# A change to a kernel

A Trainium2 kernel in Tile. Each change is traced through the code before it is run; then its result is given, and at the end why.

## The inputs

From the reference program:

~~~python
D_MODEL = 2048
BATCH = 1
SEQ = 1024
DEPTH = 1
ATT_HEAD_DIM = D_MODEL // 16
ATT_HEADS = 8
ATT_KV_HEADS = 2
ATT_WIDTH = ATT_HEADS * ATT_HEAD_DIM
ATT_KV_WIDTH = ATT_KV_HEADS * ATT_HEAD_DIM
WINDOW = 128
ATT_BLOCK = 128
ROPE_THETA = 10000.0
M_HEADS = 4
M_V_DIM = D_MODEL // 8
M_QK_DIM = M_V_DIM // 2
M_WIDTH = M_HEADS * M_V_DIM
M_QK_WIDTH = M_HEADS * M_QK_DIM
M_CHUNK = 64
MIX_WIDTH = ATT_WIDTH + M_WIDTH
IN_SIZES = (ATT_WIDTH, ATT_KV_WIDTH, ATT_KV_WIDTH, M_QK_WIDTH, M_QK_WIDTH, M_WIDTH, M_WIDTH, 4 * M_HEADS)
IN_WIDTH = ATT_WIDTH + 2 * ATT_KV_WIDTH + 2 * M_QK_WIDTH + 2 * M_WIDTH + 4 * M_HEADS
N_EXPERTS = 16
EXPERT_FF = D_MODEL // 2
CAPACITY_FACTOR = 2
EPS = 1e-6
kernel_name = "hymba_style_swa_mlstm_ec_moe_encoder"
_drawn_inputs = setup_inputs
def setup_inputs(seed: int = 0) -> dict:
    key = jax.random.key(seed)
    ks = jax.random.split(key, 16)
    f32 = jnp.float32
    nrm = lambda k, shape, scale: jax.random.normal(k, shape, f32) * scale
    f_bias = jnp.linspace(3.0, 6.0, M_HEADS, dtype=f32)
    gate_noise = nrm(ks[5], (DEPTH, 4, M_HEADS), 0.1)
    b_gates = gate_noise + jnp.stack([jnp.zeros((M_HEADS,), f32), jnp.zeros((M_HEADS,), f32), f_bias, f_bias])[None]
    return {
        "x": nrm(ks[0], (BATCH, SEQ, D_MODEL), 1.0),
        "c": nrm(ks[1], (BATCH, D_MODEL), 1.0),
        "w_ada": nrm(ks[2], (DEPTH, D_MODEL, 6 * D_MODEL), 0.5 * D_MODEL ** -0.5),
        "b_ada": nrm(ks[3], (DEPTH, 6 * D_MODEL), 0.01),
        "w_in": nrm(ks[4], (DEPTH, D_MODEL, IN_WIDTH), D_MODEL ** -0.5),
        "b_gates": b_gates,
        "q_gain": 1.0 + nrm(ks[6], (DEPTH, ATT_HEAD_DIM), 0.1),
        "k_gain": 1.0 + nrm(ks[7], (DEPTH, ATT_HEAD_DIM), 0.1),
        "sink": nrm(ks[8], (DEPTH, ATT_HEADS), 1.0),
        "m_gain": 1.0 + nrm(ks[9], (DEPTH, M_WIDTH), 0.1),
        "w_out": nrm(ks[10], (DEPTH, MIX_WIDTH, D_MODEL), MIX_WIDTH ** -0.5),
        "w_router": nrm(ks[11], (DEPTH, D_MODEL, N_EXPERTS), D_MODEL ** -0.5),
        "w_gate": nrm(ks[12], (DEPTH, N_EXPERTS, D_MODEL, EXPERT_FF), D_MODEL ** -0.5),
        "w_up": nrm(ks[13], (DEPTH, N_EXPERTS, D_MODEL, EXPERT_FF), D_MODEL ** -0.5),
        "w_down": nrm(ks[14], (DEPTH, N_EXPERTS, EXPERT_FF, D_MODEL), EXPERT_FF ** -0.5),
    }
def setup_inputs(seed=0):
    import zlib
    import numpy as np
    out = dict(_drawn_inputs(seed))
    spreads = {}
    factors = {'b_ada': 5.603, 'q_gain': 8.0, 'k_gain': 8.0, 'sink': 8.0, 'm_gain': 4.556}
    for name, (base, spread) in spreads.items():
        noise = np.random.default_rng([zlib.crc32(name.encode()), seed]).standard_normal(out[name].shape)
        drawn = base * np.exp(spread * noise) if base else spread * noise
        out[name] = __import__('jax').numpy.asarray(drawn.astype(out[name].dtype))
    for name, factor in factors.items():
        out[name] = (out[name] * factor).astype(out[name].dtype)
    return out
~~~

## The kernel

This version passes the check below. Parts that the changes do not touch are left out, as marked.

~~~python
import math
from contextlib import ExitStack
import numpy as np
import concourse.bass as bass
import concourse.tile as tile
from concourse import mybir
from concourse._compat import with_exitstack
F32 = mybir.dt.float32
F32R = mybir.dt.float32r
BF = mybir.dt.bfloat16
I32 = mybir.dt.int32
AF = mybir.ActivationFunctionType
OP = mybir.AluOpType
AX = mybir.AxisListType
PSUM = bass.MemoryType.PSUM
D = 2048
S = 1024
DH = 128
KT = D // 128
NT = S // 128
IN_W = 4624
AQ, AK, AV, MQ, MK, MV, MO, MG = 0, 1024, 1280, 1536, 2048, 2560, 3584, 4608
EPS = 1e-6
QSCALE = DH ** -0.5
BIG = 1e30
def _dram(nc, name, shape, dt=F32):
    return nc.dram_tensor(name, shape, dt, kind="Internal").ap()
def view(ap, offset, dims):
    return bass.AP(tensor=ap.tensor, offset=ap.offset + offset, ap=dims)
class Filler:
    def __init__(self):
        self.queue = []
    def add(self, gen):
        self.queue.append(gen)
    def step(self, n=1):
        while n and self.queue:
            try:
                next(self.queue[0])
                n -= 1
            except StopIteration:
                self.queue.pop(0)
    def drain(self):
        while self.queue:
            self.step()
@with_exitstack
def tile_kernel(ctx: ExitStack, tc: tile.TileContext, x, c, w_ada, b_ada, w_in, b_gates, q_gain, k_gain, sink,
# ... lines 47 to 51 left out
    w_ada, w_in, w_out, w_router = (t.rearrange("l a b -> (l a) b") for t in (w_ada, w_in, w_out, w_router))
    w_gate, w_up, w_down = (t.rearrange("l e a b -> (l e) a b") for t in (w_gate, w_up, w_down))
    qT_d = _dram(nc, "qT_d", (8, 128, S))
    kT_d = _dram(nc, "kT_d", (2, 128, S))
    v_d = _dram(nc, "v_d", (2, 128, NT, DH))
# ... lines 57 to 61 left out
    gate_d = _dram(nc, "gate_d", (16, S))
# ... lines 63 to 70 left out
    consts = ctx.enter_context(tc.tile_pool(name="consts", bufs=1))
    wp_cm = tc.tile_pool(name="wp", bufs=3)
    wp = wp_cm.__enter__()
    psA = ctx.enter_context(tc.tile_pool(name="psA", bufs=4, space=PSUM))
    psB = ctx.enter_context(tc.tile_pool(name="psB", bufs=2, space=PSUM))
    def rsqrt(dst, src, tmp):
        nc.vector.reciprocal(tmp, src)
        nc.scalar.activation(dst, tmp, AF.Sqrt)
        nc.vector.tensor_mul(tmp, dst, dst)
        nc.vector.tensor_mul(tmp, tmp, src)
        nc.vector.tensor_scalar(tmp, tmp, -0.5, 1.5, op0=OP.mult, op1=OP.add)
        nc.vector.tensor_mul(dst, dst, tmp)
    def bank(tag="s", pool=None, dt=F32):
        pool = pool or (psA if tag == "acc" else psB)
        return pool.tile([128, 512], dt, name=tag, tag=tag)
    ident = consts.tile([128, 128], F32, name="ident")
    nc.scalar.dma_start(ident, ident_in)
    ones = consts.tile([128, 128], F32, name="ones")
    nc.vector.memset(ones, 1.0)
    cols = consts.tile([128, 106], F32, name="cols")
    b_col = cols[:, 0:96]
    sc1p = consts.tile([128, 16], F32, name="sc1p")
    sh1 = consts.tile([128, 16], F32, name="sh1")
    csil = consts.tile([128, 16], F32, name="csil")
    qg = consts.tile([128, 1], F32, name="qg")
    kg = consts.tile([128, 1], F32, name="kg")
    mean = consts.tile([128, 128], F32, name="mean")
    nc.vector.memset(mean, 1.0 / DH)
    epsc = consts.tile([128, 1], F32, name="epsc")
    nc.vector.memset(epsc, EPS)
    gb = consts.tile([128, 1], F32, name="gb")
# ... lines 102 to 104 left out
    maskA = consts.tile([128, 384], F32, name="maskA")
    nc.scalar.dma_start(maskA, near)
    sinkb = consts.tile([128, 8], F32, name="sinkb")
    nc.scalar.dma_start(sinkb, view(sink, 0, [[0, 128], [1, 8]]))
    with tc.tile_pool(name="init", bufs=1, side="right") as ip:
        craw = ip.tile([128, 16], F32, name="craw")
        nc.scalar.dma_start(craw, view(c, 0, [[16, 128], [1, 16]]))
        ce = ip.tile([128, 16], F32, name="ce")
        nc.scalar.activation(ce, craw, AF.Exp, scale=-1.0)
# ... lines 114 to 116 left out
        rows = ip.tile([106, 128], F32, name="rows")
# ... lines 118 to 125 left out
        nc.vector.tensor_copy(kg, cols[:, 97:98])
    ada_fill, att_fill = Filler(), Filler()
    hp = tc.tile_pool(name="hp", bufs=1)
    hpool = hp.__enter__()
    hh = [hpool.tile([128, 2, S], F32R, name=f"hh{i}") for i in range(8)]
    hl = [hpool.tile([128, 2, S], F32R, name=f"hl{i}") for i in range(8)]
    def ada_unit(pool, u, rows_at_once, eng):
        acc = pool.tile([128, 512], F32, name="ada_acc", bufs=1)
        for j0 in range(0, 16, rows_at_once):
            t = pool.tile([128, rows_at_once, 512], F32, name="ada_w")
# ... lines 136 to 144 left out
        yield acc
    def ada_col(pool, u, dst, bcol, plus, rows_at_once, eng):
        acc = None
        for acc in ada_unit(pool, u, rows_at_once, eng):
            if acc is None:
                yield
        ps = bank("t")
        for b in range(4):
            nc.tensor.matmul(ps[:, b:b + 1], acc[:, b * 128:(b + 1) * 128], ones[:, 0:1], start=True, stop=True)
        nc.vector.scalar_tensor_tensor(dst, ps[:, 0:4], plus, bcol, op0=OP.add, op1=OP.add)
        yield
    def ada_row(pool, u, rows_at_once, eng):
        acc = None
        bias = pool.tile([1, 512], F32, name="ada_b", bufs=1)
        eng.dma_start(bias, b_ada[:, u * 512:(u + 1) * 512])
        for acc in ada_unit(pool, u, rows_at_once, eng):
            if acc is None:
                yield
        ps = bank("t")
        nc.tensor.matmul(ps[0:1], ones[:, 0:1], acc, start=True, stop=True)
        row = pool.tile([1, 512], F32, name="ada_r", bufs=1)
        nc.vector.tensor_add(row, ps[0:1], bias)
        eng.dma_start(view(mod_d, (u - 8) * 512, [[512, 1], [1, 512]]), row)
        yield
    ap_cm = tc.tile_pool(name="adap", bufs=2)
    ap = ap_cm.__enter__()
    bp_cm = tc.tile_pool(name="bias", bufs=1)
    bp = bp_cm.__enter__()
    with tc.tile_pool(name="xp", bufs=1, side="right") as xp:
        def x_pair(g):
            xt = [xp.tile([128, D], F32, name="xt", tag="xt", bufs=3) for _ in range(2)]
            dg = [xp.tile([128, 128], F32, name="dg", tag="dg", bufs=4) for _ in range(2)]
            for i in range(2):
                r = (2 * g + i) * 128
                nc.sync.dma_start(xt[i], x[r:r + 128, :])
                sq = bank("acc")
                ss = xp.tile([128, 8], F32, name="ss", tag="ss", bufs=4)
                for q in range(4):
                    nc.scalar.activation(sq, xt[i][:, q * 512:(q + 1) * 512], AF.Square, accum_out=ss[:, q:q + 1])
                nc.vector.tensor_reduce(ss[:, 4:5], ss[:, 0:4], axis=AX.X, op=OP.add)
                nc.vector.tensor_scalar(ss[:, 5:6], ss[:, 4:5], 1.0 / D, EPS, op0=OP.mult, op1=OP.add)
                rsqrt(ss[:, 6:7], ss[:, 5:6], ss[:, 7:8])
                nc.vector.tensor_scalar(dg[i], ident, ss[:, 6:7], None, op0=OP.mult)
            for kk in range(8):
                ps = bank("s" if kk % 2 else "t")
                for j in range(2):
                    for i in range(2):
                        k = 2 * kk + j
                        nc.tensor.matmul(ps[:, j * 256 + i * 128:j * 256 + (i + 1) * 128],
                                         xt[i][:, k * 128:(k + 1) * 128], dg[i], start=True, stop=True)
                p3 = ps.rearrange("p (j n) -> p j n", j=2)
                dst = hh[kk][:, :, g * 256:(g + 1) * 256]
                nc.scalar.copy(dst, p3)
                nc.vector.tensor_sub(hl[kk][:, :, g * 256:(g + 1) * 256], p3, dst)
        x_pair(0)
        x_pair(1)
        for u in range(4):
            for _ in ada_col(ap, 4 + u, sc1p[:, 4 * u:4 * u + 4], b_col[:, 16 + 4 * u:20 + 4 * u], 1.0, 2, nc.sync):
                pass
            if u < 2:
                x_pair(2 + u)
    gcol = consts.tile([128, 3, 64], F32, name="gcol")
    alb = consts.tile([128, 64], F32, name="alb")
    def gate_prep(pool):
        F, B = slice(0, 32), slice(32, 64)
        def t64(name, n=128, bufs=1):
            return pool.tile([64, n], F32, name=name, tag=name, bufs=bufs)
        gi, gf = t64("gi"), t64("gf")
        for dst, q in ((gi, 0), (gf, 2)):
# ... lines 214 to 216 left out
        nc.scalar.activation(u, u, AF.Exp, scale=-1.0)
# ... lines 218 to 223 left out
        def scan(cur, op):
            s = 1
            while s < 128:
                nxt = t64("gs", bufs=2)
                nc.vector.tensor_tensor(nxt[F, s:], cur[F, s:], cur[F, :128 - s], op)
                nc.vector.tensor_copy(nxt[F, :s], cur[F, :s])
                nc.vector.tensor_tensor(nxt[B, :128 - s], cur[B, :128 - s], cur[B, s:], op)
                nc.vector.tensor_copy(nxt[B, 128 - s:], cur[B, 128 - s:])
                cur, s = nxt, 2 * s
            return cur
# ... lines 234 to 241 left out
        M = scan(cur, OP.max)
# ... lines 243 to 272 left out
        nc.scalar.activation(e, M, AF.Exp, bias=mcol[:, 0:1], scale=-1.0)
        nc.sync.dma_start(e_d, e)
        nc.vector.tensor_add(b, b, M)
        nc.scalar.activation(b, b, AF.Exp, scale=-1.0)
        es = t64("gi")
        nc.scalar.activation(es, a, AF.Exp, bias=mcol[:, 2:3])
        nc.sync.dma_start(alb, view(al_d, 0, [[0, 128], [1, 64]]))
        yield
        ps = bank("t")
# ... lines 282 to 285 left out
    def split(raw, kt, width, scale):
        n = raw.shape[1]
        hi = wp.tile([128, n, width], F32R, name="w_hi", tag="w_hi")
        lo = wp.tile([128, n, width], F32R, name="w_lo", tag="w_lo")
        if scale is None:
            nc.scalar.copy(hi, raw)
            nc.vector.tensor_sub(lo, raw, hi)
            return hi, lo
        for j in range(n):
            s = scale[:, kt + j:kt + j + 1]
            nc.scalar.mul(hi[:, j], raw[:, j, :width], s)
            nc.vector.scalar_tensor_tensor(lo[:, j], raw[:, j, :width], s, hi[:, j], op0=OP.mult, op1=OP.subtract)
        return hi, lo
    def bias_step(accv, raw, kt):
        for j in range(raw.shape[1]):
            s = sh1[:, kt + j:kt + j + 1]
            if kt + j == 0:
                nc.vector.tensor_scalar(accv, raw[:, j], s, None, op0=OP.mult)
            else:
                nc.vector.scalar_tensor_tensor(accv, raw[:, j], s, accv, op0=OP.mult, op1=OP.add)
    def load_w(pool, col0, width, kt, n, name, bufs=None):
        raw = pool.tile([128, n, width], F32, name=name, tag=name, bufs=bufs)
        nc.sync.dma_start(raw, view(w_in, kt * 128 * IN_W + col0, [[IN_W, 128], [128 * IN_W, n], [1, width]]))
        return raw
    def bias_cols(accv, nsub):
        ps = bank("t")
        for sub in range(nsub):
            nc.tensor.matmul(ps[:, sub:sub + 1], accv[:, sub * 128:(sub + 1) * 128], ones[:, 0:1],
                             start=True, stop=True)
        col = bp.tile([128, 2], F32, name="bcol", tag="bcol", bufs=4)
        nc.vector.tensor_copy(col[:, 0:nsub], ps[:, 0:nsub])
        return col
    def mm3(ps, ah, al, bh, bl, start, stop):
        nc.tensor.matmul(ps, ah, bh, start=start, stop=False)
        nc.tensor.matmul(ps, ah, bl, start=False, stop=False)
        nc.tensor.matmul(ps, al, bh, start=False, stop=stop)
    def accv_tile(width):
        t = bp.tile([128, 512], F32, name="accv", tag="accv", bufs=2)
        return t[:, 0:width]
    def block_T(col0, evac, nsub=2, hold=None, tag="acc"):
        accs = [[bank(tag) for _ in range(2)] for _ in range(nsub)]
        accv = accv_tile(nsub * 128)
        raws, col = [], None
        for kk in range(8):
            kt = 2 * kk
            raw = hold(kt) if hold else load_w(wp, col0, 256, kt, 2, "w_raw", bufs=4)
            raws.append(raw)
            hi, lo = split(raw, kt, nsub * 128, sc1p)
            if not hold:
                bias_step(accv, raw, kt)
                if kk == 7:
                    col = bias_cols(accv, nsub)
            for sub in range(nsub):
                for half in range(2):
                    for j in range(2):
                        cs = slice(sub * 128, (sub + 1) * 128)
                        ts = slice(half * 512, (half + 1) * 512)
                        mm3(accs[sub][half], hi[:, j, cs], lo[:, j, cs], hh[kk][:, j, ts], hl[kk][:, j, ts],
                            kt + j == 0, kt + j == KT - 1)
            ada_fill.step()
            att_fill.step()
        def finish_bias():
            for i in range(8):
                bias_step(accv, raws[i], 2 * i)
            return bias_cols(accv, nsub)
        def finish(col):
            for sub in range(nsub):
                evac(sub, accs[sub], col[:, sub:sub + 1])
        if hold:
            return finish_bias, finish
        finish(col)
    def ev_tile():
        return wp.tile([128, 512], F32, name="ev", tag="ev", bufs=2)
    def block_N(col0, dst):
        accv = accv_tile(512)
        brow = bp.tile([128, 512], F32, name="brow", tag="brow", bufs=1)
        for th in range(2):
            accs = [bank("acc") for _ in range(4)]
            for kt in range(KT):
                raw = load_w(wp, col0, 512, kt, 1, "w_raw", bufs=4)
                hi, lo = split(raw, kt, 512, sc1p)
                if th == 0:
                    bias_step(accv, raw, kt)
                    if kt == KT - 1:
                        ps = bank("t")
                        nc.tensor.matmul(ps, ones, accv, start=True, stop=True)
                        nc.scalar.copy(brow, ps)
                for tt in range(4):
                    ts = slice((th * 4 + tt) * 128, (th * 4 + tt + 1) * 128)
                    mm3(accs[tt], hh[kt // 2][:, kt % 2, ts], hl[kt // 2][:, kt % 2, ts], hi[:, 0], lo[:, 0],
                        kt == 0, kt == KT - 1)
                if kt % 2:
                    ada_fill.step()
                    att_fill.step()
            for tt in range(4):
                o = ev_tile()
                nc.vector.tensor_add(o, accs[tt], brow)
                nc.scalar.dma_start(dst(th * 4 + tt), o)
    def halves(fn):
        def evac(sub, accs, col):
            for half in range(2):
                fn(sub, half, accs[half], col)
        return evac
    with tc.tile_pool(name="early", bufs=1, side="right") as ep:
        graw = ep.tile([128, KT, 16], F32, name="graw")
        nc.scalar.dma_start(graw, view(w_in, MG, [[IN_W, 128], [128 * IN_W, KT], [1, 16]]))
        gpad = ep.tile([128, KT, 128], F32, name="gpad")
# ... lines 393 to 395 left out
        rope = {}
        def head_evac(gain, sin_cos, store):
            def evac(sub, half, ps, col):
                rp = rope["pool"]
                cs, sn = rope["cos"], rope["sin"]
                ts = slice(half * 512, (half + 1) * 512)
                y = rp.tile([128, 512], F32, name="y", tag="y", bufs=2)
                sq = rp.tile([128, 512], F32, name="sq", tag="sq", bufs=1)
                nc.scalar.activation(sq, ps, AF.Square, bias=col)
                nc.scalar.activation(y, ps, AF.Identity, bias=col)
                pss = bank("s")
                nc.tensor.matmul(pss, mean, sq, start=True, stop=True)
                r = rp.tile([128, 512], F32, name="r", tag="r", bufs=1)
                v = rp.tile([128, 512], F32, name="v", tag="v", bufs=1)
                nc.scalar.activation(v, pss, AF.Identity, bias=epsc)
                nc.vector.reciprocal(sq, v)
                nc.scalar.activation(r, sq, AF.Sqrt)
                nc.gpsimd.tensor_mul(sq, r, r)
                nc.gpsimd.tensor_mul(sq, sq, v)
                nc.gpsimd.tensor_scalar(sq, sq, -0.5, 1.5, op0=OP.mult, op1=OP.add)
                nc.vector.tensor_mul(r, r, sq)
                nc.vector.scalar_tensor_tensor(y, y, gain, r, op0=OP.mult, op1=OP.mult)
                sw = rp.tile([128, 512], F32, name="sw", tag="sw", bufs=2)
                nc.sync.dma_start(sw[0:64], y[64:128])
                nc.sync.dma_start(sw[64:128], y[0:64])
                a = rp.tile([128, 512], F32, name="a", tag="a", bufs=2)
                nc.gpsimd.tensor_mul(a, y, cs[:, ts])
                nc.vector.tensor_mul(sw, sw, sn[:, ts])
                nc.vector.tensor_add(a, a, sw)
                store(sub, half, ts, a)
            return halves(evac)
        def k_store(sub, half, ts, a):
            nc.sync.dma_start(kT_d[sub, :, ts], a)
        def gate_evac(sub, half, ps, col):
            g = ev_tile()
            nc.scalar.activation(g, ps, AF.Identity, bias=col)
            for q in range(4):
                nc.sync.dma_start(gate_d[4 * q:4 * q + 4, half * 512:(half + 1) * 512], g[32 * q:32 * q + 4])
        k_bias, k_fin = block_T(AK, head_evac(kg, None, k_store),
                                hold=lambda kt: load_w(ep, AK, 256, kt, 2, f"w_hold{kt}"))
        g_bias, g_fin = block_T(0, halves(gate_evac), nsub=1, hold=lambda kt: gpad[:, kt:kt + 2], tag="s")
        for u in range(4):
            for _ in ada_col(ap, u, sh1[:, 4 * u:4 * u + 4], b_col[:, 4 * u:4 * u + 4], 0.0, 2, nc.sync):
                pass
        k_col, g_col = k_bias(), g_bias()
        nc.vector.tensor_add(g_col[:, 0:1], g_col[:, 0:1], gb)
    for u in range(8, 24):
        ada_fill.add(ada_row(ap, u, 2, nc.sync))
    with tc.tile_pool(name="rope", bufs=1, side="right") as rp:
        cosS = rp.tile([128, S], F32, name="cosS")
        nc.scalar.dma_start(cosS, cosT)
        sinS = rp.tile([128, S], F32, name="sinS")
        nc.scalar.dma_start(sinS, sinT)
        rope.update(pool=rp, cos=cosS, sin=sinS)
        k_fin(k_col)
        g_fin(g_col)
        att_fill.add(gate_prep(rp))
        def v_evac(sub, half, ps, col):
            y = rp.tile([128, 512], F32, name="y", tag="y", bufs=2)
            nc.scalar.activation(y, ps, AF.Identity, bias=col)
            pv = bank("s")
            for b in range(4):
                nc.tensor.transpose(pv[:, b * 128:(b + 1) * 128], y[:, b * 128:(b + 1) * 128], ident)
            o = rp.tile([128, 512], F32, name="a", tag="a", bufs=2)
            nc.vector.tensor_copy(o, pv)
            nc.sync.dma_start(v_d[sub, :, half * 4:half * 4 + 4, :], o)
        block_T(AV, halves(v_evac))
        for b in range(4):
            def q_store(sub, half, ts, a, b=b):
                nc.sync.dma_start(qT_d[2 * b + sub, :, ts], a)
            block_T(AQ + 256 * b, head_evac(qg, None, q_store))
    at_cm = tc.tile_pool(name="att", bufs=2, side="right")
    at = at_cm.__enter__()
    def attention():
        for g in range(2):
            kT = at.tile([128, S], F32, name="kT", tag="kT", bufs=1)
            nc.sync.dma_start(kT, kT_d[g])
            vS = at.tile([128, NT, DH], F32, name="vS", tag="vS", bufs=1)
            nc.sync.dma_start(vS, v_d[g])
            for n in range(NT):
                lo, hi = max(n - 1, 0), min(n + 2, NT)
                nk = (hi - lo) * 128
                m0 = (lo - (n - 1)) * 128
                q = at.tile([128, 4, 128], F32, name="q", tag="q")
                nc.sync.dma_start(q, view(qT_d, 4 * g * 128 * S + n * 128, [[S, 128], [128 * S, 4], [1, 128]]))
                yield
                st = at.tile([128, 5, 4], F32, name="st", tag="st")
                P, dg = [], []
                for h in range(4):
                    ps = bank("s")
                    nc.tensor.matmul(ps[:, 0:nk], q[:, h], kT[:, lo * 128:hi * 128], start=True, stop=True)
                    p = at.tile([128, 384], F32, name="P", tag="P", bufs=4)
                    nc.vector.tensor_tensor_reduce(p[:, 0:nk], ps[:, 0:nk], maskA[:, m0:m0 + nk], 1.0,
                                                   sinkb[:, 4 * g + h:4 * g + h + 1], op0=OP.add, op1=OP.max,
                                                   accum_out=st[:, 0, h:h + 1])
                    P.append(p)
                    if h % 2:
                        hs = slice(h - 1, h + 1)
                        nc.vector.tensor_scalar(st[:, 1, hs], st[:, 0, hs], -1.0, None, op0=OP.mult)
                        nc.vector.tensor_sub(st[:, 2, hs], sinkb[:, 4 * g + h - 1:4 * g + h + 1], st[:, 0, hs])
                        nc.scalar.activation(st[:, 2, hs], st[:, 2, hs], AF.Exp)
                        for e in (h - 1, h):
                            nc.scalar.activation(P[e][:, 0:nk], P[e][:, 0:nk], AF.Exp, bias=st[:, 1, e:e + 1],
                                                 accum_out=st[:, 3, e:e + 1])
                        nc.vector.tensor_add(st[:, 3, hs], st[:, 3, hs], st[:, 2, hs])
                        nc.vector.reciprocal(st[:, 4, hs], st[:, 3, hs])
                        for e in (h - 1, h):
                            d = at.tile([128, 128], F32, name="dg", tag="dg", bufs=4)
                            nc.gpsimd.tensor_scalar(d, ident, st[:, 4, e:e + 1], None, op0=OP.mult)
                            dg.append(d)
                        yield
                PT = []
                for b in range(hi - lo):
                    pp = bank("t")
                    for h in range(4):
                        nc.tensor.matmul(pp[:, h * 128:(h + 1) * 128], P[h][:, b * 128:(b + 1) * 128], dg[h],
                                         start=True, stop=True)
                    t = at.tile([128, 512], F32, name="PT", tag="PT", bufs=3)
                    if b == 1:
                        nc.vector.tensor_copy(t, pp)
                    else:
                        nc.scalar.copy(t, pp)
                    PT.append(t)
                    yield
                po = bank("t")
                for b in range(hi - lo):
                    nc.tensor.matmul(po, vS[:, lo + b], PT[b], start=b == 0, stop=b == hi - lo - 1)
                o = at.tile([128, 4, 128], F32, name="ao", tag="ao", bufs=1)
                nc.scalar.copy(o.rearrange("p h t -> p (h t)"), po)
                nc.sync.dma_start(view(mix_d, 4 * g * 128 * S + n * 128, [[S, 128], [128 * S, 4], [1, 128]]), o)
                yield
    att_fill.add(attention())
    for b in range(2):
        def mk_evac(sub, half, ps, col, b=b):
            o = ev_tile()
            nc.scalar.activation(o, ps, AF.Identity, bias=col)
            nc.scalar.dma_start(mkT_d[2 * b + sub, :, half * 512:(half + 1) * 512], o)
        def mq_evac(sub, half, ps, col, b=b):
            o = ev_tile()
            nc.vector.tensor_scalar(o, ps, col, QSCALE, op0=OP.add, op1=OP.mult)
            nc.scalar.dma_start(mqT_d[2 * b + sub, :, half * 512:(half + 1) * 512], o)
        block_T(MK + 256 * b, halves(mk_evac))
        block_T(MQ + 256 * b, halves(mq_evac))
    for b in range(2):
        block_N(MV + 512 * b, lambda t, b=b: mv_d[t * 128:(t + 1) * 128, b * 512:(b + 1) * 512])
    for b in range(4):
        def mo_evac(sub, half, ps, col, b=b):
            if half == 0:
                nc.vector.tensor_scalar(col, col, -1.0, None, op0=OP.mult)
            o = ev_tile()
            nc.scalar.activation(o, ps, AF.Exp, bias=col, scale=-1.0)
            nc.vector.tensor_scalar(o, o, 1.0, None, op0=OP.add)
            nc.vector.reciprocal(o, o)
            nc.scalar.dma_start(smo_d[2 * b + sub, :, half * 512:(half + 1) * 512], o)
        block_T(MO + 256 * b, halves(mo_evac))
# ... lines 551 to 559 left out
    mx_cm = tc.tile_pool(name="mx", bufs=1)
    mx = mx_cm.__enter__()
    def mix_tile(k):
        raw = mx.tile([128, S], F32, name="mxr", tag="mxr", bufs=2)
        nc.sync.dma_start(raw, mix_d[k])
        h = mx.tile([128, S], F32R, name=f"mxh{k % 8}", tag=f"mxh{k % 8}")
        l = mx.tile([128, S], F32R, name=f"mxl{k % 8}", tag=f"mxl{k % 8}")
        nc.scalar.copy(h, raw)
        nc.vector.tensor_sub(l, raw, h)
        return h, l
    def out_block(tg, nb, mixes, k0):
        accs = [bank("acc") for _ in range(4)]
        for k in range(8):
            raw = wp.tile([128, 1, 512], F32, name="w_raw", tag="w_raw", bufs=4)
# ... lines 574 to 583 left out
    def mlstm(ml):
        msk = ml.tile([128, 2, 128], F32, name="msk", tag="msk", bufs=1)
        nc.sync.dma_start(msk, after)
        for h in range(4):
            qT = ml.tile([128, S], F32, name="mqT", tag="mqT")
            nc.sync.dma_start(qT, mqT_d[h])
            kT = ml.tile([128, S], F32, name="mkT", tag="mkT")
            nc.sync.dma_start(kT, mkT_d[h])
            V = ml.tile([128, NT, 257], F32, name="mV", tag="mV")
            nc.sync.dma_start(V[:, :, 0:256], view(mv_d, h * 256, [[1024, 128], [128 * 1024, NT], [1, 256]]))
            nc.gpsimd.memset(V[:, :, 256:257], 1.0)
            E = ml.tile([128, 2, S], F32, name="mE", tag="mE", bufs=2)
            nc.sync.dma_start(E, view(M_d, h * S, [[0, 128], [4 * S, 2], [1, S]]))
            qe = ml.tile([128, 2, S], F32, name="mqe", tag="mqe", bufs=2)
            nc.sync.dma_start(qe, view(e_d, h * S, [[0, 128], [4 * S, 2], [1, S]]))
            smo = ml.tile([128, 2, S], F32, name="msm", tag="msm")
            nc.sync.dma_start(smo, view(smo_d, 2 * h * 128 * S, [[S, 128], [128 * S, 2], [1, S]]))
            ke = ml.tile([128, 2, S], F32, name="mke", tag="mke")
            C = ml.tile([128, 2, NT, 257], F32, name="mC", tag="mC")
            hs = ml.tile([128, NT, 256], F32, name="mh", tag="mh")
            st = ml.tile([128, 8, NT], F32, name="mst", tag="mst", bufs=2)
# ... lines 605 to 644 left out
            for c in range(NT):
# ... lines 646 to 660 left out
                t1 = ml.tile([128, 256], F32, name="mt1", tag="mt1", bufs=2)
# ... lines 662 to 669 left out
            for c in range(0, NT, 2):
                pT = bank("t")
                for i in range(2):
                    dg = ml.tile([128, 128], F32, name="mdg", tag="mdg", bufs=2)
# ... lines 674 to 686 left out
    with tc.tile_pool(name="ml", bufs=1, side="right") as ml:
# ... lines 688 to 705 left out
    rt = ctx.enter_context(tc.tile_pool(name="route", bufs=1, side="right"))
    ew = ctx.enter_context(tc.tile_pool(name="ew", bufs=4, side="right"))
    o3_cm = tc.tile_pool(name="o3", bufs=2, side="right")
    o3 = o3_cm.__enter__()
    wr = rt.tile([128, KT, 16], F32, name="wr")
    nc.sync.dma_start(wr, view(w_router, 0, [[16, 128], [128 * 16, KT], [1, 16]]))
    rows2 = o3.tile([32, 128], F32, name="rows2", bufs=1)
# ... lines 713 to 715 left out
    mcols = rt.tile([128, 32], F32, name="mcols")
    nc.vector.tensor_copy(mcols, pt[:, 0:32])
    pr = o3.tile([128, KT, 16], F32, name="pr", bufs=1)
    nc.vector.tensor_mul(pr, wr, mcols[:, 0:16, None].to_broadcast([128, KT, 16]))
    prs = o3.tile([128, 16], F32, name="prs", bufs=1)
# ... lines 721 to 723 left out
    lbias = rt.tile([128, 16], F32, name="lbias")
# ... lines 725 to 727 left out
    sh2x = rt.tile([128, 16], F32, name="sh2x")
    sc2x = rt.tile([128, 16], F32, name="sc2x")
# ... lines 730 to 732 left out
    g1b = o3.tile([128, D], F32, name="g1b", bufs=1)
    nc.sync.dma_start(g1b, view(mod_d, 0, [[0, 128], [1, D]]))
    g2b = rt.tile([128, D], F32, name="g2b")
    nc.sync.dma_start(g2b, view(mod_d, 3 * D, [[0, 128], [1, D]]))
    lg = rt.tile([128, NT, 16], F32, name="lg")
    ssq = rt.tile([128, NT, 4], F32, name="ssq")
    rs = rt.tile([128, 4, NT], F32, name="rs")
    aff = rt.tile([128, NT, 16], F32, name="aff")
    mixes = [None] * 8
    for tg in range(2):
        for nb in range(4):
# ... lines 744 to 746 left out
            for k, accs in enumerate(out_block(tg, nb, mixes, 8)):
                if k < 4:
                    r = (tg * 4 + k) * 128
                    pa = o3.tile([128, 512], F32, name="pa", bufs=3)
                    nc.sync.dma_start(pa, pa_d[r:r + 128, ns])
                    xr = o3.tile([128, 512], F32, name="xr", bufs=3)
                    nc.sync.dma_start(xr, x[r:r + 128, ns])
                    pre.append((pa, xr))
            for tt in range(4):
# ... lines 756 to 762 left out
                xq = o3.tile([128, 512], F32, name="xq", bufs=1)
# ... lines 764 to 769 left out
                xT = o3.tile([128, 512], F32, name="xT", bufs=2)
# ... lines 771 to 783 left out
        L = lg[:, g]
# ... lines 785 to 797 left out
    info = rt.tile([128, NT, 16, 8], BF, name="info")
    slot = rt.tile([128, NT, 16], F32, name="slot")
    iot = rt.tile([128, 128], F32, name="iot")
    nc.gpsimd.iota(iot, pattern=[[1, 128]], base=0, channel_multiplier=0, allow_small_or_imprecise_dtypes=True)
    with tc.tile_pool(name="top", bufs=1, side="right") as tp:
        affT = [tp.tile([16, S], F32, name=f"affT{i}") for i in range(2)]
# ... lines 804 to 808 left out
        v8 = tp.tile([16, 128], F32, name="v8")
# ... lines 810 to 816 left out
        thr = tp.tile([128, 16], F32, name="thr")
        nc.vector.tensor_copy(thr, pt[:, 0:16])
        ge = tp.tile([128, NT, 2, 16], F32, name="ge")
# ... lines 820 to 822 left out
        geb = tp.tile([128, NT + 1, 2, 16], BF, name="geb")
        nc.vector.tensor_copy(geb[:, 0:NT], ge)
        gx = tp.tile([128, NT + 1, 2, 16], BF, name="gx")
# ... lines 826 to 828 left out
        tri = tp.tile([128, 128], BF, name="tri")
# ... lines 830 to 832 left out
        onb = tp.tile([128, 128], BF, name="onb")
# ... lines 834 to 838 left out
        rk = tp.tile([128, NT + 1, 2, 16], F32, name="rk")
        nc.vector.tensor_scalar(rk, ppv, -1000.0, None, op0=OP.add)
        cg = tp.tile([128, 16], F32, name="cg")
# ... lines 842 to 845 left out
        nc.vector.tensor_scalar(slot, slot, 999.0, None, op0=OP.add)
        rem = tp.tile([128, NT, 16], F32, name="rem")
        src = tp.tile([128, NT, 16], F32, name="src")
        pcol = tp.tile([128, 1], F32, name="pcol")
# ... lines 850 to 854 left out
        for base, v in ((2, aff), (5, src)):
# ... lines 856 to 860 left out
    mo_p = ctx.enter_context(tc.tile_pool(name="moe", bufs=2))
    def prep(e):
        oh = mo_p.tile([128, NT, 128], BF, name="oh")
# ... lines 864 to 868 left out
        mt = mo_p.tile([128, 12], F32, name="mt")
        nc.vector.tensor_copy(mt[:, 0:8], pm[:, 0:8])
        nc.vector.tensor_scalar(mt[:, 8:9], mt[:, 0:1], 128.0, None, op0=OP.mult)
        idx = mo_p.tile([128, 1], I32, name="idx")
# ... lines 873 to 877 left out
        dg = mo_p.tile([128, 128], F32, name="edg")
        nc.vector.tensor_scalar(dg, ident, mt[:, 10:11], None, op0=OP.mult)
        xg = mo_p.tile([128, D], F32, name="xg")
# ... lines 881 to 883 left out
    def tokens_T(p):
        xh = mo_p.tile([128, KT, 128], F32R, name="xh", bufs=1)
        xl = mo_p.tile([128, KT, 128], F32R, name="xl", bufs=1)
        for q in range(4):
            ps = bank("t")
            tmp = mo_p.tile([128, 512], F32, name="xtmp", bufs=1)
# ... lines 890 to 900 left out
    def chunk(src, offset, ld):
        raw = ew.tile([128, 4, 1024], F32, name="ew", tag="ew")
        nc.sync.dma_start(raw, view(src, offset, [[4 * ld, 128], [ld, 4], [1, 1024]]))
        for j in range(4):
            hi = mo_p.tile([128, 1024], F32R, name="ehi", bufs=3)
            lo = mo_p.tile([128, 1024], F32R, name="elo", bufs=3)
            nc.scalar.copy(hi, raw[:, j])
            nc.vector.tensor_sub(lo, raw[:, j], hi)
            yield j, hi, lo
    def gate_up(e, p):
        accs = []
        for src in (w_gate, w_up):
# ... lines 913 to 920 left out
        hid = mo_p.tile([128, 1024], F32, name="hid", bufs=1)
        for q in range(2):
            sg = mo_p.tile([128, 512], F32, name="sg", bufs=2)
# ... lines 924 to 928 left out
    def down(e, p):
        hh = mo_p.tile([128, 8, 128], F32R, name="hTh", bufs=1)
        hl = mo_p.tile([128, 8, 128], F32R, name="hTl", bufs=1)
# ... lines 932 to 940 left out
        y = mo_p.tile([128, D], F32, name="y", bufs=2)
        for half in range(2):
# ... lines 943 to 955 left out
    E = 16
# ... lines 957 to 965 left out
_INS = ["x", "c", "w_ada", "b_ada", "w_in", "b_gates", "q_gain", "k_gain", "sink", "m_gain", "w_out", "w_router",
# ... lines 967 to 972 left out
    cos, sin = np.cos(ang).astype(f).T, np.sin(ang).astype(f).T
# ... lines 974 to 976 left out
    after = np.stack([np.where(t >= s, 0.0, BIG), np.where(t <= s, 0.0, BIG)], 1).astype(f)
# ... lines 978 to 981 left out
def bind(nc, inputs):
    arrays, args = {}, []
    given = [(n, np.ascontiguousarray(inputs[n])) for n in _INS] + list(_constants().items())
    for name, a in given:
        a = np.ascontiguousarray(a)
        arrays[f"in_{name}_dram"] = a
        args.append(nc.dram_tensor(f"in_{name}_dram", a.shape, mybir.dt.from_np(a.dtype), kind="ExternalInput").ap())
    args.append(nc.dram_tensor("out_0_dram", (1, S, D), F32, kind="ExternalOutput").ap())
    return arrays, args
def kernel(**inputs):
    import concourse.bacc as _bacc
    from concourse.bass_utils import run_bass_kernel_spmd as _run
    nc = _bacc.Bacc("TRN2", target_bir_lowering=False, num_devices=1)
    arrays, args = bind(nc, inputs)
    with tile.TileContext(nc) as tc:
        tile_kernel(tc, *args)
    r = _run(nc, [arrays], core_ids=[0])
    return r.results[0]["out_0_dram"]
~~~

## The check

Each version is built for the chip and then run in the instruction-level simulator with its race detector on. The run must end, and the outputs must be finite and agree with the reference within bounds. A version can fail by a data race, a semaphore race, a deadlock, NaN or inf, wrong values, a read of memory that it has not written, or a refusal by the build. The simulator fills memory that was never written with NaN and refuses most reads of bytes that still belong to an earlier tile. Tile gives a tile its slot at its first write; tiles of one tag take their slots in the order in which the code first writes them, while other ready work may be reordered; a deadlock over slots is found when the kernel is built. The race detector takes semaphore waits and drains, with what follows from them, as order. Queue order serves between TensorE's matmuls and transposes, except in the row-tile case below; on another engine it does not order a compute instruction's write after an earlier compute instruction's read, whatever the distance. It also counts as data races, when nothing orders them, two engines on one PSUM bank and 32-partition quadrant, reads included; two matmuls from different row tiles of one tiling mode into one bank and quadrant; and two Pool instructions in which different Q7 cores both read or both write the same 16 partitions, the cores being counted from each operand's start partition. A wait on an engine's compute instruction covers its earlier compute instructions. Most reads of SBUF or PSUM bytes last written under another tensor's name are refused, padding included.

## Change 1, to the kernel above

~~~diff
--- before.py
+++ after.py
@@ -74,8 +74,8 @@
     psA = ctx.enter_context(tc.tile_pool(name="psA", bufs=4, space=PSUM))
     psB = ctx.enter_context(tc.tile_pool(name="psB", bufs=2, space=PSUM))
     def rsqrt(dst, src, tmp):
-        nc.vector.reciprocal(tmp, src)
-        nc.scalar.activation(dst, tmp, AF.Sqrt)
+        nc.scalar.activation(tmp, src, AF.Ln)
+        nc.scalar.activation(dst, tmp, AF.Exp, scale=-0.5)
         nc.vector.tensor_mul(tmp, dst, dst)
         nc.vector.tensor_mul(tmp, tmp, src)
         nc.vector.tensor_scalar(tmp, tmp, -0.5, 1.5, op0=OP.mult, op1=OP.add)
@@ -89,15 +89,13 @@
     nc.vector.memset(ones, 1.0)
     cols = consts.tile([128, 106], F32, name="cols")
     b_col = cols[:, 0:96]
-    sc1p = consts.tile([128, 16], F32, name="sc1p")
+    sc1p = [consts.tile([128, 4], F32, name=f"sc1p{u}") for u in range(4)]
     sh1 = consts.tile([128, 16], F32, name="sh1")
     csil = consts.tile([128, 16], F32, name="csil")
     qg = consts.tile([128, 1], F32, name="qg")
     kg = consts.tile([128, 1], F32, name="kg")
     mean = consts.tile([128, 128], F32, name="mean")
     nc.vector.memset(mean, 1.0 / DH)
-    epsc = consts.tile([128, 1], F32, name="epsc")
-    nc.vector.memset(epsc, EPS)
     gb = consts.tile([128, 1], F32, name="gb")
     nc.vector.memset(gb, 0.0)
     for g in range(4):
@@ -125,6 +123,7 @@
         nc.vector.tensor_scalar(qg, cols[:, 96:97], QSCALE, None, op0=OP.mult)
         nc.vector.tensor_copy(kg, cols[:, 97:98])
     ada_fill, att_fill = Filler(), Filler()
+    nc.scalar.preload_act_table_set("natural_log_exp_and_others")
     hp = tc.tile_pool(name="hp", bufs=1)
     hpool = hp.__enter__()
     hh = [hpool.tile([128, 2, S], F32R, name=f"hh{i}") for i in range(8)]
@@ -166,10 +165,8 @@
         nc.vector.tensor_add(row, ps[0:1], bias)
         eng.dma_start(view(mod_d, (u - 8) * 512, [[512, 1], [1, 512]]), row)
         yield
-    ap_cm = tc.tile_pool(name="adap", bufs=2)
-    ap = ap_cm.__enter__()
-    bp_cm = tc.tile_pool(name="bias", bufs=1)
-    bp = bp_cm.__enter__()
+    ae_cm = tc.tile_pool(name="adae", bufs=4, side="right")
+    ae = ae_cm.__enter__()
     with tc.tile_pool(name="xp", bufs=1, side="right") as xp:
         def x_pair(g):
             xt = [xp.tile([128, D], F32, name="xt", tag="xt", bufs=3) for _ in range(2)]
@@ -196,13 +193,12 @@
                 dst = hh[kk][:, :, g * 256:(g + 1) * 256]
                 nc.scalar.copy(dst, p3)
                 nc.vector.tensor_sub(hl[kk][:, :, g * 256:(g + 1) * 256], p3, dst)
-        x_pair(0)
-        x_pair(1)
-        for u in range(4):
-            for _ in ada_col(ap, 4 + u, sc1p[:, 4 * u:4 * u + 4], b_col[:, 16 + 4 * u:20 + 4 * u], 1.0, 2, nc.sync):
-                pass
-            if u < 2:
-                x_pair(2 + u)
+        for g in range(4):
+            x_pair(g)
+    ap_cm = tc.tile_pool(name="adap", bufs=2)
+    ap = ap_cm.__enter__()
+    bp_cm = tc.tile_pool(name="bias", bufs=1)
+    bp = bp_cm.__enter__()
     gcol = consts.tile([128, 3, 64], F32, name="gcol")
     alb = consts.tile([128, 64], F32, name="alb")
     def gate_prep(pool):
@@ -292,7 +288,8 @@
             nc.vector.tensor_sub(lo, raw, hi)
             return hi, lo
         for j in range(n):
-            s = scale[:, kt + j:kt + j + 1]
+            k = kt + j
+            s = scale[k // 4][:, k % 4:k % 4 + 1]
             nc.scalar.mul(hi[:, j], raw[:, j, :width], s)
             nc.vector.scalar_tensor_tensor(lo[:, j], raw[:, j, :width], s, hi[:, j], op0=OP.mult, op1=OP.subtract)
         return hi, lo
@@ -322,16 +319,17 @@
     def accv_tile(width):
         t = bp.tile([128, 512], F32, name="accv", tag="accv", bufs=2)
         return t[:, 0:width]
-    def block_T(col0, evac, nsub=2, hold=None, tag="acc"):
-        accs = [[bank(tag) for _ in range(2)] for _ in range(nsub)]
-        accv = accv_tile(nsub * 128)
-        raws, col = [], None
+    def block_T(col0, evac, nsub=2, raws=None, shifted=True, before=None, pace=1):
+        accs = [[bank("acc") for _ in range(2)] for _ in range(nsub)]
+        accv = accv_tile(nsub * 128) if shifted else None
+        col = None
         for kk in range(8):
             kt = 2 * kk
-            raw = hold(kt) if hold else load_w(wp, col0, 256, kt, 2, "w_raw", bufs=4)
-            raws.append(raw)
+            if before:
+                before(kk)
+            raw = raws(kt) if raws else load_w(wp, col0, 256, kt, 2, "w_raw", bufs=4)
             hi, lo = split(raw, kt, nsub * 128, sc1p)
-            if not hold:
+            if shifted:
                 bias_step(accv, raw, kt)
                 if kk == 7:
                     col = bias_cols(accv, nsub)
@@ -342,18 +340,11 @@
                         ts = slice(half * 512, (half + 1) * 512)
                         mm3(accs[sub][half], hi[:, j, cs], lo[:, j, cs], hh[kk][:, j, ts], hl[kk][:, j, ts],
                             kt + j == 0, kt + j == KT - 1)
-            ada_fill.step()
+            ada_fill.step(pace)
             att_fill.step()
-        def finish_bias():
-            for i in range(8):
-                bias_step(accv, raws[i], 2 * i)
-            return bias_cols(accv, nsub)
-        def finish(col):
-            for sub in range(nsub):
-                evac(sub, accs[sub], col[:, sub:sub + 1])
-        if hold:
-            return finish_bias, finish
-        finish(col)
+        for sub in range(nsub):
+            for half in range(2):
+                evac(sub, half, accs[sub][half], col[:, sub:sub + 1] if shifted else None)
     def ev_tile():
         return wp.tile([128, 512], F32, name="ev", tag="ev", bufs=2)
     def block_N(col0, dst):
@@ -381,11 +372,22 @@
                 o = ev_tile()
                 nc.vector.tensor_add(o, accs[tt], brow)
                 nc.scalar.dma_start(dst(th * 4 + tt), o)
-    def halves(fn):
-        def evac(sub, accs, col):
-            for half in range(2):
-                fn(sub, half, accs[half], col)
+    raw_d = _dram(nc, "raw_d", (10, 128, 512))
+    def keep(base):
+        def evac(sub, half, ps, col):
+            o = ev_tile()
+            nc.scalar.copy(o, ps)
+            nc.scalar.dma_start(raw_d[base + 2 * sub + half], o)
         return evac
+    def scale_unit(kk):
+        if kk % 2 == 0:
+            u = kk // 2
+            for _ in ada_col(ae, 4 + u, sc1p[u], b_col[:, 16 + 4 * u:20 + 4 * u], 1.0, 2, nc.sync):
+                pass
+    block_T(AK, keep(0), shifted=False, before=scale_unit)
+    for u in range(4):
+        ada_fill.add(ada_col(ae, u, sh1[:, 4 * u:4 * u + 4], b_col[:, 4 * u:4 * u + 4], 0.0, 2, nc.sync))
+    block_T(AV, keep(4), shifted=False, pace=3)
     with tc.tile_pool(name="early", bufs=1, side="right") as ep:
         graw = ep.tile([128, KT, 16], F32, name="graw")
         nc.scalar.dma_start(graw, view(w_in, MG, [[IN_W, 128], [128 * IN_W, KT], [1, 16]]))
@@ -393,52 +395,80 @@
         nc.gpsimd.memset(gpad, 0.0)
         for g in range(4):
             nc.vector.tensor_copy(gpad[:, :, 32 * g:32 * g + 4], graw[:, :, 4 * g:4 * g + 4])
-        rope = {}
-        def head_evac(gain, sin_cos, store):
-            def evac(sub, half, ps, col):
-                rp = rope["pool"]
-                cs, sn = rope["cos"], rope["sin"]
-                ts = slice(half * 512, (half + 1) * 512)
-                y = rp.tile([128, 512], F32, name="y", tag="y", bufs=2)
-                sq = rp.tile([128, 512], F32, name="sq", tag="sq", bufs=1)
-                nc.scalar.activation(sq, ps, AF.Square, bias=col)
-                nc.scalar.activation(y, ps, AF.Identity, bias=col)
-                pss = bank("s")
-                nc.tensor.matmul(pss, mean, sq, start=True, stop=True)
-                r = rp.tile([128, 512], F32, name="r", tag="r", bufs=1)
-                v = rp.tile([128, 512], F32, name="v", tag="v", bufs=1)
-                nc.scalar.activation(v, pss, AF.Identity, bias=epsc)
-                nc.vector.reciprocal(sq, v)
-                nc.scalar.activation(r, sq, AF.Sqrt)
-                nc.gpsimd.tensor_mul(sq, r, r)
-                nc.gpsimd.tensor_mul(sq, sq, v)
-                nc.gpsimd.tensor_scalar(sq, sq, -0.5, 1.5, op0=OP.mult, op1=OP.add)
-                nc.vector.tensor_mul(r, r, sq)
-                nc.vector.scalar_tensor_tensor(y, y, gain, r, op0=OP.mult, op1=OP.mult)
-                sw = rp.tile([128, 512], F32, name="sw", tag="sw", bufs=2)
-                nc.sync.dma_start(sw[0:64], y[64:128])
-                nc.sync.dma_start(sw[64:128], y[0:64])
-                a = rp.tile([128, 512], F32, name="a", tag="a", bufs=2)
-                nc.gpsimd.tensor_mul(a, y, cs[:, ts])
-                nc.vector.tensor_mul(sw, sw, sn[:, ts])
-                nc.vector.tensor_add(a, a, sw)
-                store(sub, half, ts, a)
-            return halves(evac)
-        def k_store(sub, half, ts, a):
-            nc.sync.dma_start(kT_d[sub, :, ts], a)
-        def gate_evac(sub, half, ps, col):
-            g = ev_tile()
-            nc.scalar.activation(g, ps, AF.Identity, bias=col)
-            for q in range(4):
-                nc.sync.dma_start(gate_d[4 * q:4 * q + 4, half * 512:(half + 1) * 512], g[32 * q:32 * q + 4])
-        k_bias, k_fin = block_T(AK, head_evac(kg, None, k_store),
-                                hold=lambda kt: load_w(ep, AK, 256, kt, 2, f"w_hold{kt}"))
-        g_bias, g_fin = block_T(0, halves(gate_evac), nsub=1, hold=lambda kt: gpad[:, kt:kt + 2], tag="s")
-        for u in range(4):
-            for _ in ada_col(ap, u, sh1[:, 4 * u:4 * u + 4], b_col[:, 4 * u:4 * u + 4], 0.0, 2, nc.sync):
-                pass
-        k_col, g_col = k_bias(), g_bias()
-        nc.vector.tensor_add(g_col[:, 0:1], g_col[:, 0:1], gb)
+        block_T(0, keep(8), nsub=1, raws=lambda kt: gpad[:, kt:kt + 2], shifted=False, pace=2)
+    ada_fill.drain()
+    ae_cm.__exit__(None, None, None)
+    def with_shift(col0, width, base, evac):
+        nsub = max(width // 128, 1)
+        accv = accv_tile(width)
+        for kk in range(8):
+            t = ap.tile([128, 2, 512], F32, name="ada_w")
+            raw = t[:, :, 0:width]
+            nc.sync.dma_start(raw, view(w_in, kk * 256 * IN_W + col0, [[IN_W, 128], [128 * IN_W, 2], [1, width]]))
+            bias_step(accv, raw, 2 * kk)
+            if kk % 2:
+                yield
+        if width < 128:
+            acc16, accv = accv, bp.tile([128, 128], F32, name="accp", tag="accp", bufs=1)
+            nc.vector.memset(accv, 0.0)
+            for g in range(4):
+                nc.vector.tensor_copy(accv[:, 32 * g:32 * g + 4], acc16[:, 4 * g:4 * g + 4])
+        col = bias_cols(accv, nsub)
+        if width < 128:
+            nc.vector.tensor_add(col[:, 0:1], col[:, 0:1], gb)
+        yield
+        for sub in range(nsub):
+            for half in range(2):
+                t = ev_tile()
+                nc.sync.dma_start(t, raw_d[base + 2 * sub + half])
+                evac(sub, half, t, col[:, sub:sub + 1])
+                yield
+    rope = {}
+    def head_evac(gain, store):
+        def evac(sub, half, ps, col):
+            rp = rope["pool"]
+            cs, sn = rope["cos"], rope["sin"]
+            ts = slice(half * 512, (half + 1) * 512)
+            y = rp.tile([128, 512], F32, name="y", tag="y", bufs=2)
+            sq = rp.tile([128, 512], F32, name="sq", tag="sq", bufs=1)
+            nc.scalar.activation(sq, ps, AF.Square, bias=col)
+            nc.scalar.activation(y, ps, AF.Identity, bias=col)
+            pss = bank("s")
+            nc.tensor.matmul(pss, mean, sq, start=True, stop=True)
+            r = rp.tile([128, 512], F32, name="r", tag="r", bufs=1)
+            v = rp.tile([128, 512], F32, name="v", tag="v", bufs=1)
+            nc.vector.tensor_scalar(v, pss, EPS, None, op0=OP.add)
+            nc.scalar.activation(r, v, AF.Ln)
+            nc.scalar.activation(r, r, AF.Exp, scale=-0.5)
+            nc.gpsimd.tensor_mul(sq, r, r)
+            nc.gpsimd.tensor_mul(sq, sq, v)
+            nc.gpsimd.tensor_scalar(sq, sq, -0.5, 1.5, op0=OP.mult, op1=OP.add)
+            nc.vector.tensor_mul(r, r, sq)
+            nc.vector.scalar_tensor_tensor(y, y, gain, r, op0=OP.mult, op1=OP.mult)
+            sw = rp.tile([128, 512], F32, name="sw", tag="sw", bufs=2)
+            nc.sync.dma_start(sw[0:64], y[64:128])
+            nc.sync.dma_start(sw[64:128], y[0:64])
+            a = rp.tile([128, 512], F32, name="a", tag="a", bufs=2)
+            nc.gpsimd.tensor_mul(a, y, cs[:, ts])
+            nc.vector.tensor_mul(sw, sw, sn[:, ts])
+            nc.gpsimd.tensor_add(a, a, sw)
+            store(sub, half, ts, a)
+        return evac
+    def k_store(sub, half, ts, a):
+        nc.sync.dma_start(kT_d[sub, :, ts], a)
+    def gate_evac(sub, half, ps, col):
+        nc.scalar.activation(ps, ps, AF.Identity, bias=col)
+        for q in range(4):
+            nc.sync.dma_start(gate_d[4 * q:4 * q + 4, half * 512:(half + 1) * 512], ps[32 * q:32 * q + 4])
+    def v_evac(sub, half, ps, col):
+        rp = rope["pool"]
+        nc.scalar.activation(ps, ps, AF.Identity, bias=col)
+        pv = bank("s")
+        for b in range(4):
+            nc.tensor.transpose(pv[:, b * 128:(b + 1) * 128], ps[:, b * 128:(b + 1) * 128], ident)
+        o = rp.tile([128, 512], F32, name="a", tag="a", bufs=2)
+        nc.vector.tensor_copy(o, pv)
+        nc.sync.dma_start(v_d[sub, :, half * 4:half * 4 + 4, :], o)
     for u in range(8, 24):
         ada_fill.add(ada_row(ap, u, 2, nc.sync))
     with tc.tile_pool(name="rope", bufs=1, side="right") as rp:
@@ -447,23 +477,15 @@
         sinS = rp.tile([128, S], F32, name="sinS")
         nc.scalar.dma_start(sinS, sinT)
         rope.update(pool=rp, cos=cosS, sin=sinS)
-        k_fin(k_col)
-        g_fin(g_col)
+        att_fill.add(with_shift(AK, 256, 0, head_evac(kg, k_store)))
+        att_fill.add(with_shift(MG, 16, 8, gate_evac))
         att_fill.add(gate_prep(rp))
-        def v_evac(sub, half, ps, col):
-            y = rp.tile([128, 512], F32, name="y", tag="y", bufs=2)
-            nc.scalar.activation(y, ps, AF.Identity, bias=col)
-            pv = bank("s")
-            for b in range(4):
-                nc.tensor.transpose(pv[:, b * 128:(b + 1) * 128], y[:, b * 128:(b + 1) * 128], ident)
-            o = rp.tile([128, 512], F32, name="a", tag="a", bufs=2)
-            nc.vector.tensor_copy(o, pv)
-            nc.sync.dma_start(v_d[sub, :, half * 4:half * 4 + 4, :], o)
-        block_T(AV, halves(v_evac))
+        att_fill.add(with_shift(AV, 256, 4, v_evac))
         for b in range(4):
             def q_store(sub, half, ts, a, b=b):
                 nc.sync.dma_start(qT_d[2 * b + sub, :, ts], a)
-            block_T(AQ + 256 * b, head_evac(qg, None, q_store))
+            block_T(AQ + 256 * b, head_evac(qg, q_store))
+        att_fill.drain()
     at_cm = tc.tile_pool(name="att", bufs=2, side="right")
     at = at_cm.__enter__()
     def attention():
@@ -534,20 +556,16 @@
             o = ev_tile()
             nc.vector.tensor_scalar(o, ps, col, QSCALE, op0=OP.add, op1=OP.mult)
             nc.scalar.dma_start(mqT_d[2 * b + sub, :, half * 512:(half + 1) * 512], o)
-        block_T(MK + 256 * b, halves(mk_evac))
-        block_T(MQ + 256 * b, halves(mq_evac))
+        block_T(MK + 256 * b, mk_evac)
+        block_T(MQ + 256 * b, mq_evac)
     for b in range(2):
         block_N(MV + 512 * b, lambda t, b=b: mv_d[t * 128:(t + 1) * 128, b * 512:(b + 1) * 512])
     for b in range(4):
         def mo_evac(sub, half, ps, col, b=b):
-            if half == 0:
-                nc.vector.tensor_scalar(col, col, -1.0, None, op0=OP.mult)
             o = ev_tile()
-            nc.scalar.activation(o, ps, AF.Exp, bias=col, scale=-1.0)
-            nc.vector.tensor_scalar(o, o, 1.0, None, op0=OP.add)
-            nc.vector.reciprocal(o, o)
+            nc.scalar.activation(o, ps, AF.Sigmoid, bias=col)
             nc.scalar.dma_start(smo_d[2 * b + sub, :, half * 512:(half + 1) * 512], o)
-        block_T(MO + 256 * b, halves(mo_evac))
+        block_T(MO + 256 * b, mo_evac)
     att_fill.drain()
     ada_fill.drain()
     at_cm.__exit__(None, None, None)
~~~

### Trace

1. Hunks in order.
 - `rsqrt`: reciprocal and Sqrt become Ln and Exp(-0.5).
 - `sc1p`: one [128,16] tile becomes a list of four [128,4] tiles. `epsc` is removed.
 - `preload_act_table_set` is added.
 - Pools: `ae` is new (right side, bufs=4). `ap` and `bp` open after `xp` closes. The four `x_pair` calls run in a row.
 - `split`: indexing goes through the list.
 - `block_T`: new arguments `raws`, `shifted`, `before`, `pace`. `evac` is called per half.
 - `raw_d` (10,128,512), `keep` and `scale_unit` are new. AK, AV and the gates are projected without their shift.
 - `with_shift` computes the bias later and reads `raw_d`.
 - `head_evac`, `gate_evac` and `v_evac` are moved. `v` goes to VectorE, the last add goes to gpsimd.
 - The rope block queues three `with_shift` generators around `gate_prep` and drains. `mo_evac` uses Sigmoid.

2. `rsqrt`. For `x_pair` the call is `rsqrt(ss[:, 6:7], ss[:, 5:6], ss[:, 7:8])`. tmp = ln(src), dst = exp(-0.5·ln src) = src^-0.5. Then tmp = dst², times src, -0.5·tmp+1.5, dst·tmp. `src` is never overwritten and is at least EPS, so Ln is finite. The start value may be off by a few hundred ulp, and the Newton step squares that error away. In `head_evac`, `v` = pss + EPS keeps Ln's argument positive, `r` is overwritten in place by Exp, and `sq` is rebuilt from `r` and `v`. Same formula, finite.

3. Does any ACTIVATE run against a missing table? Exp, Ln, Square, Identity and Copy dominate, then Sigmoid comes in `mo_evac`. The Trainium skill's page on ScalarE's activation LUTs says a pass of the compiler back end places a load before each activation that needs one, and that `natural_log_exp_and_others` holds exp and ln. Whether the builder accepts the preload call by that name is not settled by any printed line; nothing printed contradicts it either.

4. `sc1p` list. `scale_unit(kk)` runs at kk=0,2,4,6 with u=0,1,2,3, writing `sc1p[u]` from `ps[:, 0:4]`, 1.0 and `b_col[:, 16+4u:20+4u]`. `split` at kk=0 reads k=0,1 from list entry 0; kk=1 reads k=2,3 from entry 0; kk=4 reads k=8,9 from entry 2, columns 0 and 1; kk=7 reads k=14,15 from entry 3, columns 2 and 3. Every column is written earlier in program order. `before(kk)` precedes `split`, and Tile adds the semaphore.

5. PSUM in the first blocks. AK takes four "acc" banks from psA (bufs=4). `scale_unit` takes a "t" bank of psB while these accumulate. psB has "s" and "t" with 2 each, so 8 banks in all, as before. Does the bias column matmul disturb an open accumulation? It lands in a different bank, so `start=True` clears no bits of the accumulators.

6. `keep`. Copy of PSUM into an `ev` tile, then a DMA to `raw_d[base + 2*sub + half]`: AK 0..3, AV 4..7, gates (nsub=1, base 8) 8 and 9. `with_shift` reads with bases 0, 4 and 8 by the same formula; for MG, `max(16 // 128, 1)` is 1, giving 8 and 9. All ten slices are written before a read. The write is on the scalar queue and the read on the sync queue; Tile tracks accesses and makes the reader wait.

7. `sh1`. Four `ada_col` generators on `ae` enter `ada_fill`. AV steps 3 at a time and the gates 2 at a time. However many yields the hidden part of `ada_unit` has, `ada_fill.drain()` finishes them before `ae_cm.__exit__`. Does any reader of `sh1` run earlier? AK, AV and the gates have `shifted=False`, so `bias_step` is skipped. Its first reads come from AQ block 0 and `with_shift`, after the drain.

8. Pool nesting. Right side: `ae` opens, `xp` opens and closes, `early` opens and closes, `ae` exits, then `rope`. Left: consts, wp, hp, ap, bp, unchanged order for the later exits. Last in, first out holds on both sides.

9. Space, in bytes per partition. hp 16·8192 = 131072. wp: w_hi 6144 + w_lo 6144 + w_raw 8192 + ev 4096 = 24576. ap: 8192+2048+2048+2048 = 14336. bp: accv 4096, brow 2048, bcol 128, accp 512 = 6784. consts about 4928. Left total 181696.
 - att: 4096+4096+4096+192+6144+2048+6144+2048 = 28864, total 210560 against about 212,800.
 - early phase: ae 16384+2048 plus graw 1024 and gpad 8192 = 27648, total 209344.
 - xp phase: 160576 + 18432 + 24576+2048+128 = 205760.
 - rope: 26624 plus the tiles of `gate_prep`, which are partly left out. That leaves about 4,500, about nine 512-byte tiles. The printed tags are `gi`, `gf` and two `gs`. The growth there is accp 512 plus about 32 in consts, so this one cannot be closed exactly.

10. `with_shift(AK)`, by hand. Step 1: kk=0 and 1, `ada_w` tiles in `ap` (bufs=2), DMA at offset kk·256·IN_W + col0, equal to kt·128·IN_W with kt=2kk. `bias_step` at kt+j=0 writes `accv` by `tensor_scalar`, so no unwritten byte is read. Step 4 ends at kk=7. Step 5 makes `bias_cols`. Steps 6 to 9 evacuate four halves. A tile `t` is loaded and consumed before each yield.

11. Can `accv` (bufs=2) deadlock? AQ block 0 holds one and AK's generator the other until step 5. Block 1 starts after step 8 with both free. MG starts at step 10 with one held by block 1, and finishes at step 14. AV's generator comes only after `gate_prep`; generators in one Filler run one at a time, and block_T calls do too. At most two are live.

12. Gates. `accv_tile(16)` feeds `acc16`; the new `accp` is memset and receives `accv[:, 32g:32g+4]` from `acc16[:, 4g:4g+4]`, matching the gpad layout. `bias_cols(accv, 1)` reads all 128 columns, written. `gb` is added once. `gate_evac` writes `gate_d` rows from partitions 32q..32q+3 and is queued before `gate_prep`, so the scan reads finished rows.

13. The moved evacuations. `rope` is filled before the first `with_shift` step. The `ps` of these paths is an SBUF `ev` tile, so DMA from it is legal. In AQ blocks `ps` is PSUM, read only by ScalarE. `nc.gpsimd.tensor_add(a, a, sw)` has only SBUF operands, all from partition 0, so each Q7 core keeps its own partitions. `pss` goes to VectorE, not Pool. `v_evac` transposes fp32 into a "s" bank and `v_d` gets sub, half·4..+4, as before.

14. Ends and lifetimes. `att_fill.drain()` sits inside the `rope` pool, so `gate_prep` and AV's shift finish before `rp` closes, and `attention` is queued only after `kT_d`, `v_d` and `qT_d` are written in program order.

15. `mo_evac`. Sigmoid(ps+col) equals 1/(1+exp(-ps-col)); the removed negation of `col` goes with the removed scale=-1. Without it, does `half == 1` need a negated column? No, both halves use the plain `col`.

16. Removed names. `halves`, `epsc`, `hold` and `finish` have no remaining printed use. Left-out lines of `mlstm`, `out_block` and others cannot be checked for them.

17. Weighing. No printed line gives a race, a missing write or a wrong index. The riskiest new access is the late read of `raw_d` with a shift from `sh1`, closed by `ada_fill.drain()` before the first `with_shift` and by the equal index formula. What remains is the preload call and the rope-phase space. The forecast is that the version passes.

Verdict before the run: it passes the check (chance of passing: 82 in 100).

### Result

The version passed the check.

## Why change 1 passed

A near version deadlocked:

~~~text
DeadlockException: Deadlock detected!
Tile accv_2369 (needed by I-2370, InstMemset from kernel.py::413) is waiting for a slot of tag 'accv' (without tag= or offset=, a tile's tag is its name) of pool 'bias' (bufs=2); all of that tag's slots are held by accv_2077, accv_2184.
Tile ada_b_2736 (needed by I-2737, InstDMACopy from kernel.py::158) is waiting for a slot of tag 'ada_b' (without tag= or offset=, a tile's tag is its name) of pool 'adap' (bufs=1); all of that tag's slots are held by ada_b_2177.
[cut]
~~~

From that version to this one:

~~~diff
--- before.py
+++ after.py
@@ -410,5 +410,5 @@
                 yield
         if width < 128:
-            acc16, accv = accv, accv_tile(128)
+            acc16, accv = accv, bp.tile([128, 128], F32, name="accp", tag="accp", bufs=1)
             nc.vector.memset(accv, 0.0)
             for g in range(4):
~~~

The place where this could most easily have broken is the pool tag `accv`, which has two slots. `with_shift(MG, 16, 8, gate_evac)` runs inside the AQ blocks. The AK generator yields nine times, so MG's first step is `att_fill` step 10, in the second AQ block (steps 9 to 16). Step 14, at kk=5, pads the 16 columns. The block's own `accv` is still open there, since `bias_cols` comes only at kk=7. `acc16` is open too, because the four `tensor_copy` calls read it after the memset.

`bp.tile([128, 128], F32, name="accp", tag="accp", bufs=1)` gives the padded copy its own slot, so two `accv` tiles are live.

The near version used `accv_tile(128)` there, a third tile of that tag. Its message names an `InstMemset` waiting for `accv_2369`, with both slots held by `accv_2077` and `accv_2184`. Those two are likely `acc16` and the block's tile. `acc16` is released only by copies that follow the memset. The block's tile is released only after its own `bias_cols` at kk=7, whose "t" bank is first written after that of MG's `bias_cols`, which itself waits for the memset. That likely closes the cycle over both slots. The `ada_b` wait is likely a consequence; the message is cut.

The rule that a tag's slots must cover all tiles live at once comes from the message and the stated check.

On a chip. No chip run of this version is shown, and a pass in the simulator leaves that open.

The trace in hindsight. The forecast was right. Step 11 decided it: it counted the `accv` tiles and placed MG's start at step 10 and its finish at step 14. The start recounts correctly. Step 14 is where the padding and `bias_cols` end MG's use of `accv`. It did not name `accp` as the reason that only two are live, and step 12 treated `accp` for its values only. Its words "finishes at step 14" are false for the MG generator as a whole: two evacuations follow, and it yields seven times, at steps 10 to 16. The count of two live tiles is not affected. 

The sums in step 9 recount: left side 181696, att total 210560, rope remainder about 4,500. Step 17 ranked the `raw_d` read as riskiest; the near run points to the `accv` slots instead.

The pass settles the doubts left open in steps 3 and 9 for the builder: the preload call and the rope-phase space beside the partly hidden `gate_prep`. Step 16 rested on left-out lines for remaining uses of removed names.

To carry over. When a generator interleaved with a block takes scratch tiles from a tag the block also uses, count every tile of that tag live at each step, including an old tile still read after the new one's first write.
